# A change to a kernel

A Trainium2 kernel in raw Bass. Each change is traced through the code before it is run; then its result is given, and at the end why.

## The inputs

From the reference program:

~~~python
D_MODEL = 1024
BATCH = 1
SEQ = 512
DEPTH = 2
H_A = 8
D_A = 64
H_I = 4
D_I = 64
TOPK_MAX = 256
H_B = 4
D_B = 64
D_FF = 2816
CONV_W = 3
PLE_DIM = 256
ROPE_THETA = 10000.0
Q_BLOCK = 128
EPS = 1e-6
W_A = H_A * D_A
W_B = H_B * 2 * D_B
N_IN = W_A + D_A + D_A + H_I * D_I + D_I + H_I + 2 * (H_B * 2 * D_B) + W_B + 2 * D_MODEL
N_MEM = 256
MIX_WIDTH = D_MODEL
N_GROUPS = 4
GROUP_WIDTH = MIX_WIDTH // N_GROUPS
CONF_WIDTH = 31
HG_HEADS = 4
HG_DK = GROUP_WIDTH // HG_HEADS
HG_DV = GROUP_WIDTH // HG_HEADS
HG_CHUNK = 64
SC_WIDTH = 3
MLA_HEADS = 4
MLA_NOPE = 64
MLA_ROPE = 32
MLA_V = GROUP_WIDTH // MLA_HEADS
MLA_Q_LORA = 256
MLA_KV_LORA = 128
ROPE_BASE = 10000.0
XA_HEADS = 4
XA_HEAD_DIM = 64
D_FF_2 = -(-8 * D_MODEL // (3 * 256)) * 256
A_COLS = 2 * GROUP_WIDTH
B_COLS = 5 * GROUP_WIDTH
C_COLS = 3 * GROUP_WIDTH
D_COLS = MLA_Q_LORA + MLA_KV_LORA + MLA_ROPE
IN_COLS = A_COLS + B_COLS + C_COLS + D_COLS
_drawn_inputs = setup_inputs
def setup_inputs(seed=0):
    out = dict(first_inputs(seed))
    for name, value in second_inputs(seed + 1).items():
        if name != "x":
            out[name + "_2"] = value
    return out
def setup_inputs(seed=0):
    import zlib
    import numpy as np
    out = dict(_drawn_inputs(seed))
    spreads = {}
    factors = {'g_qa': 5.93,
     'g_ka': 5.137,
     'g_ple_norm': 3.36,
     'g_mix_2': 4.262,
     'a_dw_b_2': 6.914,
     'a_ln_g_2': 8.0,
     'a_ln_b_2': 8.0,
     'h_onorm_g_2': 8.0,
     'c_dw_b_2': 8.0,
     'm_qa_g_2': 8.0,
     'm_kva_g_2': 8.0,
     'm_qn_g_2': 8.0,
     'm_kn_g_2': 8.0,
     'g_branch_2': 7.024,
     'g_xq_2': 8.0,
     'g_mem_2': 8.0,
     'x_qn_g_2': 8.0,
     'x_kn_g_2': 8.0,
     'g_ffn_2': 8.0}
    for name, (base, spread) in spreads.items():
        noise = np.random.default_rng([zlib.crc32(name.encode()), seed]).standard_normal(out[name].shape)
        drawn = base * np.exp(spread * noise) if base else spread * noise
        out[name] = __import__('jax').numpy.asarray(drawn.astype(out[name].dtype))
    for name, factor in factors.items():
        out[name] = (out[name] * factor).astype(out[name].dtype)
    return out
~~~

## The kernel

This version passes the check below. Parts that the changes do not touch are left out, as marked.

~~~python
import numpy as np
import concourse.bass as bass
from concourse import mybir
F32 = mybir.dt.float32
F32R = mybir.dt.float32r
I32 = mybir.dt.int32
U8 = mybir.dt.uint8
ALU = mybir.AluOpType
ACT = mybir.ActivationFunctionType
LOG_EXP = "natural_log_exp_and_others"
AX = mybir.AxisListType
P = 128
SEQ = 512
NT = SEQ // P
# ... lines 15 to 27 left out
def tiles_first():
    qa, ka, va, qi, ki, wi = 0, 512, 576, 640, 896, 960
    qb, kb, vb, ga, gb = 964, 1476, 1988, 2500, 3524
# ... lines 31 to 53 left out
def column_tile(w, cols):
    k = w.shape[0] // P
    return w[:, cols].reshape(k, P, len(cols)).transpose(1, 0, 2).reshape(P, -1)
# ... lines 57 to 60 left out
def pack_first(w_in, w_branch_a, w_branch_b, w_out, w_up, w_down, w_ple_gate, w_ple_proj):
    out = []
    for l in range(DEPTH):
        tiles = []
# ... lines 65 to 91 left out
        out.append(np.stack([padded(t) for t in tiles]))
# ... lines 93 to 97 left out
        self.at, self.n = {}, 0
    def add(self, name, width):
        self.at[name] = (self.n, self.n + width)
# ... lines 101 to 103 left out
for _n, _w in (("g_mix", KC), ("g_ffn", KC), ("g_ple", KC), ("g_qa", 1), ("g_ka", 1), ("g_qb", 1), ("g_kb", 1),
               ("g_sub", 1), ("conv_w", 3 * 2 * FC), ("conv_b", 2 * FC), ("lam_q1", 64), ("lam_k1", 64),
               ("lam_q2", 64), ("lam_k2", 64), ("lam_init", 2)):
    FIRST_SMALL.add(_n, _w)
def pack_first_small(g_mix, g_ffn, g_ple, g_qa, g_ka, g_qb, g_kb, g_sub, conv_w, conv_b, lam):
    out = np.zeros((DEPTH, P, FIRST_SMALL.n), np.float32)
    def put(l, name, v):
        a, b = FIRST_SMALL.at[name]
        out[l, :, a:b] = v
# ... lines 113 to 136 left out
def pack_second(w_in, wuq, wukv, w_out, x_wq, x_wkv, x_wo, w13, w2):
    out = []
    for l in range(DEPTH):
        tiles = []
        for cols in tiles_second():
            if cols[0] is None:
                w = np.zeros((D, len(cols)), np.float32)
                w[:, 64:] = w_in[l][:, cols[64:]]
# ... lines 145 to 151 stand in the diff
            tiles.append(column_tile(x_wkv[l], k_cols[c * P:(c + 1) * P]))
        for c in range(KC):
            tiles.append(column_tile(w_out[l], list(range(c * P, c * P + P))))
# ... lines 155 to 164 left out
        for c, n in DOWN_ORDER:
            a, b = K_SPLIT[n]
            tiles.append(column_tile(w2[l][a * P:b * P], list(range(c * P, c * P + P))))
        assert len(tiles) == SECOND_TILES
        out.append(np.stack([padded(t) for t in tiles]))
    return np.stack(out)
# ... lines 171 to 177 stand in the diff
    out = np.zeros((DEPTH, P, SECOND_SMALL.n), np.float32)
    def put(l, name, v):
        a, b = SECOND_SMALL.at[name]
        out[l, : v.shape[0], a:b] = v
    for l in range(DEPTH):
        for name, v in (("g_mix", g_mix), ("g_branch", g_branch), ("g_xq", g_xq), ("g_mem", g_mem), ("g_ffn", g_ffn),
                        ("a_b", a_b), ("ln_g", ln_g), ("ln_b", ln_b), ("onorm", onorm), ("c_b", c_b), ("qa_g", qa_g),
                        ("kva_g", kva_g)):
            put(l, name, columns(v[l]))
        put(l, "a_w", np.concatenate([columns(a_w[l, j]) for j in range(31)], 1))
# ... lines 188 to 201 stand in the diff
    def put(name, v):
        a, b = CONST.at[name]
        c[:, a:b] = v
# ... lines 205 to 207 left out
    rot = np.zeros((64, 64), np.float32)
# ... lines 209 to 213 left out
    causal[:, SEQ - P:] = np.where(np.arange(P)[None, :] <= np.arange(P)[:, None], 0.0, -MASKED)
    put("causal", causal)
    inv = np.float32(1.0) / np.power(np.float32(10000.0), np.arange(0, 64, 2, dtype=np.float32) / np.float32(64))
# ... lines 217 to 229 stand in the diff
    return c
LEVELS = [64, 32, 16, 8, 4, 2, 1]
# ... lines 232 to 235 left out
        same = (i[:, None] // (2 * m)) == (i[None, :] // (2 * m))
# ... lines 237 to 259 left out
        self.sem, self.raw, self.high, self.low, self.tiles, self.total = sem, raw, high, low, tiles, len(tiles)
# ... lines 261 to 290 left out
def product(pe, acc, lhs, rhs, first, last):
    pe.matmul(acc, lhs[0], rhs[1], start=first, stop=False)
    pe.matmul(acc, lhs[1], rhs[0], start=False, stop=False)
    return pe.matmul(acc, lhs[0], rhs[0], start=False, stop=last)
def part(pair, *index):
    return pair[0][index], pair[1][index]
class Norms:
    def __init__(self, sem, items, roots, banks, eps):
        self.sem, self.items, self.roots, self.banks, self.eps = sem, items, roots, banks, eps
        self.ends, n = [], 0
        for it in items:
# ... lines 302 to 307 left out
        sem, n = self.sem, 0
# ... lines 309 to 316 left out
        for i, it in enumerate(self.items):
# ... lines 318 to 329 left out
        sem, n = self.sem, 0
        for i, it in enumerate(self.items):
# ... lines 332 to 340 left out
            pe.matmul(self.banks[i % 2][0:p, 0:w], it["ones"][0:p, 0:p], sq, start=True, stop=True).then_inc(sem("norm_summed"), 1)
# ... lines 342 to 346 left out
        sem, sq = self.sem, self.items[i]["squares"]
# ... lines 348 to 355 left out
        sem = self.sem
# ... lines 357 to 359 left out
        for i, it in enumerate(self.items):
# ... lines 361 to 385 left out
        self.sem, self.name, self.xs, self.gain, self.pairs, self.acc, self.squares = sem, name, xs, gain, pairs, acc, squares
# ... lines 387 to 406 left out
    def total(self, pe, bank, ones, carried=False):
        if not carried:
            pe.wait_ge(self.sig("added"), KC - 1)
        pe.matmul(bank, ones, self.acc, start=True, stop=True).then_inc(self.sig("total"), 1)
    def rstd(self, act, out, bank, eps):
        act.wait_ge(self.sig("total"), 1)
        act.activation(out, bank, ACT.Ln, scale=1.0 / D, bias=eps).then_inc(self.sig("log"), 1)
        act.wait_ge(self.sig("log"), 1)
        act.activation(out, out, ACT.Exp, scale=-0.5).then_inc(self.sig("rstd"), 1)
# ... lines 416 to 418 left out
    def __init__(self, dve, sem, scores, top8, work, done=0, announced=False):
        self.dve, self.sem, self.scores, self.top8, self.work, self.done, self.steps = dve, sem, scores, top8, work, done, 0
# ... lines 421 to 444 left out
def build(nc, x_in, w1, small1, const_in, p_in, w2, small2, masks_in, mem_in, pos_in, out):
    sem = Semaphores(nc)
# ... lines 447 to 451 left out
    S = sb("slots", [P, SLOTS, SEQ])
# ... lines 453 to 456 left out
    const = sb("const", [P, CONST.n])
    small = sb("small", [P, max(FIRST_SMALL.n, SECOND_SMALL.n)])
    tmp_at = -(-nc.sbuf_base // 32) * 32
    tmp = sb("tmp", [P, 10, SEQ])
    TR = twin("tmp_r", tmp_at, [P, 10, SEQ])
    pt_at = -(-nc.sbuf_base // 32) * 32
    PT = sb("PT", [P, 2, NT, SEQ])
# ... lines 464 to 472 left out
    col = sb("col", [P, 64])
    rs = sb("rs", [P, SEQ])
    gains = sb("gains", [P, 2 * DEPTH * KC])
    banks = [nc.alloc_psum_tensor(f"bank{i}", [P, SEQ], F32) for i in range(8)]
    def cst(name):
        a, b = CONST.at[name]
        return const[:, a:b]
# ... lines 480 to 482 left out
    def s2(name, i=0, n=1):
        a, _ = SECOND_SMALL.at[name]
        return small[:, a + i:a + i + n]
    eps = cst("eps")
# ... lines 487 to 513 left out
        two = []
# ... lines 515 to 524 left out
    def one(heads, maps, scale, q, k, width, bias, v, m_out, out_of, n_blocks, causal, neg_lambda=None, query_col=None, out_free=None):
        return dict(heads=heads, maps=maps, scale=scale, q=q, k=k, width=width, bias=bias, v=v, m_out=m_out, out_of=out_of, n_blocks=n_blocks,
                    causal=causal, neg_lambda=neg_lambda, query_col=query_col, out_free=out_free)
    def attention_work(*kinds, side_act=None, side_dve=None, side_pool=None, side_pe=None):
        units, first, heads = [], [0], []
# ... lines 530 to 535 left out
        N = len(units)
# ... lines 537 to 582 left out
                    mm.then_inc(sem("pv_done"), 2)
# ... lines 584 to 589 left out
                    mm.then_inc(sem("pv_done"), 1)
# ... lines 591 to 622 left out
                        act.wait_ge(sem("pv_done"), g - 1)
# ... lines 624 to 629 left out
                    act.wait_ge(sem("pv_done"), g + 1)
# ... lines 631 to 647 left out
                            dve.tensor_tensor_reduce(tmp[:, LOGIT + s % 4, 0:width(n)], banks[s % 4][:, 0:width(n)], a["bias"](i),
                                                     1.0, -2 * MASKED, ALU.add, ALU.min, st(0, s)).then_inc(sem("max_ready"), 1)
# ... lines 650 to 653 left out
                            dve.tensor_scalar(st(1, s), st(0, s), a["query_col"](h, i), -1.0, ALU.mult, ALU.mult).then_inc(sem("neg_ready"), 1)
                        else:
                            dve.tensor_scalar(st(1, s), st(0, s), -a["scale"], None, ALU.mult).then_inc(sem("neg_ready"), 1)
# ... lines 657 to 693 left out
    def attention(weights, prefetch, work, before=None, first_act=None):
# ... lines 695 to 772 left out
    def first_project(layer, weights, prep):
# ... lines 774 to 777 left out
        XG, SQ, RS, T1, T2 = 0, 2, 4, 6, 8
# ... lines 779 to 798 left out
        with nc.Block() as block:
            @block.sync
            def _(sp):
                sp.dma_start(small[:, 0:FIRST_SMALL.n], small1[layer]).then_inc(sem("load_small"), 16)
                weights.load(sp, base + EARLY + PARTS)
            @block.tensor
            def _(pe):
                def evacuated(j):
                    pe.wait_ge(sem("xg_ready"), j + 1)
                    if normed(j):
                        pe.wait_ge(sem("square_ready"), nth(j) + 1)
# ... lines 810 to 816 left out
                        pe.wait_ge(sem("sin_done"), j)
                    pe.matmul(banks[2][:, :], cst("rot"), tmp[:, XG + j % 2, :], start=True, stop=True).then_inc(sem("rotated"), 1)
# ... lines 819 to 822 left out
                        pe.matmul(banks[3][:, :], cst("heads"), tmp[:, SQ + n % 2, :], start=True, stop=True).then_inc(sem("head_sum"), 1)
# ... lines 824 to 827 left out
                        pe.wait_ge(sem("rope_done"), 3)
# ... lines 829 to 863 left out
                pe.wait_ge(sem("sin_done"), NR)
# ... lines 865 to 867 left out
                act.wait_ge(sem("load_small"), 16)
# ... lines 869 to 871 left out
                        act.wait_ge(sem("rotated"), j - 1)
                        act.wait_ge(sem("cos_done"), j - 1)
                    gain = rope[j][1]
                    act.activation(tmp[:, XG + j % 2, :], bank_of(j)[:, :], ACT.Copy, scale=s1(gain) if gain else 1.0).then_inc(sem("xg_ready"), 1)
# ... lines 876 to 878 left out
                            act.wait_ge(sem("head_sum"), n - 1)
                        act.activation(tmp[:, SQ + n % 2, :], bank_of(j)[:, :], ACT.Square).then_inc(sem("square_ready"), 1)
# ... lines 881 to 924 left out
                dve.wait_ge(sem("load_small"), 16)
# ... lines 926 to 934 left out
                    dve.wait_ge(sem("rotated"), j + 1)
                    if j >= 2:
                        dve.wait_ge(sem("sum_done"), j - 1)
                    dve.tensor_tensor(tmp[:, T2 + j % 2, :], banks[2][:, :], cst("sin"), ALU.mult).then_inc(sem("sin_done"), 1)
                    if normed(j):
                        n = nth(j)
                        dve.wait_ge(sem("head_sum"), n + 1)
# ... lines 942 to 944 left out
                            dve.wait_ge(sem("rope_done"), j - 1)
# ... lines 946 to 952 left out
                        dve.wait_ge(sem("sum_done"), j + 1)
                        if query(j):
                            dve.scalar_tensor_tensor(out, T3[j % 2], -0.125, r, ALU.mult, ALU.mult).then_inc(sem("rope_done"), 1)
                        else:
                            dve.tensor_tensor(out, T3[j % 2], r, ALU.mult).then_inc(sem("rope_done"), 1)
                    elif rope[j][0] == KI:
                        dve.wait_ge(prep.sig("rstd"), 1)
                        dve.wait_ge(sem("sum_done"), j + 1)
# ... lines 961 to 1031 left out
    def first_attentions(layer, weights):
        base = layer * FIRST_TILES + EARLY
        UB, N = 4 * NT, 12 * NT
# ... lines 1035 to 1421 left out
    CQ, CKV, KR, G, GA, GB, XIN, TAP_A = 48, 50, 51, 52, 52, 54, 54, 56
    Y, SCANNED, MQ, MK, MV = 8, 40, 16, 20, 40
    LATENT = [pair(24, 27), pair(25, 14), pair(26, 15)]
    LATENT_SQ, LATENT_R = (16, 17, 18), (19, 20)
    G_MAX, G_DIF, G_EXP, G_SUM, G_INV, LOW, ONE_LOW = 0, 4, 12, 20, 24, 28, 32
    QUERY_R, EPS96 = 36, 54
    B_R, DEVIATION, KEY_R = 36, 44, (45, 46, 47, 38)
    NL = len(LEVELS)
    PAD = 15
    def second_mixer(layer, weights, prep):
# ... lines 1432 to 1439 left out
        N = len(places)
        SIGN, SIGP = K, Q_B
        Vn = tmp[:, 0:4, :].rearrange("p a n -> p (a n)").rearrange("p (d b e) -> p d b e", d=2, b=NT)
        OFF = [tmp[:, 4:8, :].rearrange("p a n -> p (a n)"), wide(K)]
# ... lines 1444 to 1454 stand in the diff
        HALVES_AFTER = {13: 1, 14: 1, 15: 1, 16: 1, 17: 1, 18: 1, 19: 2, 20: 2, 21: 2, 22: 2, 23: 2}
        def bank_of(j):
# ... lines 1457 to 1479 left out
        with nc.Block() as block:
# ... lines 1481 to 1485 left out
            def _(pe):
                def tile(j):
                    if j >= 4:
                        pe.wait_ge(sem("evacuated"), j - 1)
                    p = 96 if j == AT_KR else P
                    dense(pe, weights, bank_of(j)[0:p, :], u_all, cols=p)
# ... lines 1492 to 1524 left out
                def off_scores(c):
# ... lines 1526 to 1531 left out
                    for second, at, k, q in blocks:
                        for e in range(2):
                            r = slice(64 * e, 64 * e + 64)
                            mm = pe.matmul(banks[2 + 2 * e + second][:, at:at + P], k[r, :], q[r, :], start=True, stop=True)
                    mm.then_inc(sem("off_scored"), 1)
                def scan_values(c):
# ... lines 1538 to 1543 stand in the diff
                    for j in range(NT):
                        w = (NT - 1 - j) * P
# ... lines 1546 to 1557 left out
                    mm.then_inc(sem("pv_done"), 2)
# ... lines 1559 to 1564 left out
                        score(lv, half)
                pe.wait_ge(sem("evacuated"), N)
# ... lines 1567 to 1572 stand in the diff
                        pe.matmul(banks[0][:, :], cst("ones"), S[:, LATENT_SQ[0], :], start=True, stop=False)
                        mm = pe.matmul(banks[0][:, :], cst("ones"), S[:, LATENT_SQ[1], :], start=False, stop=True)
# ... lines 1575 to 1580 left out
                    scan_values(c)
                wq = weights.next(pe)
# ... lines 1583 to 1645 stand in the diff
                    m = 2 ** (lv - 1)
                    for hd in range(4 * half, 4 * half + 4):
# ... lines 1648 to 1654 left out
                def rest(lv):
                    m = 2 ** (lv - 2)
                    if lv >= 2:
                        act.wait_ge(sem("q_level"), lv - 1)
# ... lines 1659 to 1665 left out
                        act.activation(twos(wide(q_of(lv)), m)[:, :, 0, :], twos(wide(q_of(lv - 1)), m)[:, :, 0, :], ACT.Copy).then_inc(sem("q_rest"), 1)
                        act.activation(twos(wide(k_of(lv)), m)[:, :, 1, :], twos(wide(k_of(lv - 1)), m)[:, :, 1, :], ACT.Copy).then_inc(sem("k_rest"), 1)
                prep.rstd(act, rs[:, :], banks[5][:, :], eps)
                for j in range(N):
# ... lines 1670 to 1681 left out
                    if j == AT_V + 3:
                        for n in range(4):
                            act.wait_ge(sem("v_turned"), n + 1)
                            d, half = n // 2, n % 2
                            act.activation(Vn[:, d, 2 * half:2 * half + 2, :], banks[2 + n][:, :].rearrange("p (b e) -> p b e", b=2), ACT.Copy).then_inc(sem("v_ready"), 1)
                    if j == AT_GA + 2:
                        for c in range(2):
                            act.wait_ge(sem("evacuated"), AT_GA + c + 1)
# ... lines 1690 to 1696 left out
                for c, slot in enumerate((CQ, CQ + 1, CKV)):
                    act.wait_ge(sem("tile_done"), base + N)
                    act.activation(S[:, LATENT_SQ[c], :], S[:, slot, :], ACT.Square).then_inc(sem("latent_square"), 1)
                def off_copies(c):
                    act.wait_ge(sem("off_scored"), c + 1)
                    if c >= 2:
                        act.wait_ge(sem("pv_done"), 2 * (c - 1))
                    for e in range(2):
                        for second in range(2):
                            at = 1024 * e + 384 * second
                            act.activation(OFF[c % 2][:, at:at + 384], banks[2 + 2 * e + second][:, 0:384], ACT.Copy).then_inc(sem("off_ready"), 1)
                off_copies(0)
                for i, features in ((0, 256), (1, P)):
                    act.wait_ge(sem("latent_sum"), i + 1)
                    act.activation(S[:, LATENT_R[i], :], banks[i][:, :], ACT.Ln, scale=1.0 / features, bias=eps).then_inc(sem("latent_log"), 1)
# ... lines 1712 to 1780 stand in the diff
                n = [0]
                taps_done = [0]
# ... lines 1783 to 1787 left out
                def evacuate(j):
                    lo, hi = (64, 96) if j == AT_KR else (0, P)
                    dve.wait_ge(sem("tile_done"), base + j + 1)
                    dve.tensor_tensor(places[j], bank_of(j)[lo:hi, :], rs[lo:hi, :], ALU.mult).then_inc(sem("evacuated"), 1)
# ... lines 1792 to 1803 left out
                def row_product(n, by, ready, count):
                    dve.wait_ge(sem(ready), count)
                    dve.wait_ge(sem("evacuated"), (AT_A, AT_A + 1, AT_GC, AT_GC + 1)[n] + 1)
# ... lines 1807 to 1886 left out
                dve.wait_ge(sem("q_level"), LAST)
                dve.wait_ge(sem("q_rest"), NL)
# ... lines 1889 to 1894 stand in the diff
                    for slot, g in (((CQ, s2("qa_g", 0)), (CQ + 1, s2("qa_g", 1))), ((CKV, s2("kva_g")),))[i]:
                        dve.scalar_tensor_tensor(S[:, slot, :], S[:, slot, :], g, r, ALU.mult, ALU.mult).then_inc(sem("latent_out"), 1)
                for i, slot in enumerate((CQ, CQ + 1, CKV)):
                    dve.wait_ge(sem("latent_high"), i + 1)
                    dve.tensor_tensor(LATENT[i][1], S[:, slot, :], LATENT[i][0].bitcast(F32), ALU.subtract).then_inc(sem("latent_low"), 1)
# ... lines 1900 to 1902 left out
                for c in range(2):
                    dve.wait_ge(sem("tap_c"), 5 + c)
                    y = S[:, Y + 4 + c, :]
                    dve.tensor_tensor(y, S[:, GB + c, :], y, ALU.mult).then_inc(sem("branch_c"), 1)
# ... lines 1907 to 1927 stand in the diff
                    pool.wait_ge(sem("a_scored"), 8 * (lv - 1))
                    if lv == 1:
                        pool.wait_ge(sem("forget"), 4)
                        pool.wait_ge(sem("reversed"), 2)
                        pool.tensor_tensor(wide(q_of(1)), wide(Q), wide(F), ALU.mult).then_inc(sem("q_level"), 1)
# ... lines 1933 to 1937 left out
                    pool.wait_ge(sem("q_level"), lv - 1)
                    pool.tensor_tensor(twos(wide(q_of(lv)), m)[:, :, 1, :], twos(wide(q_of(lv - 1)), m)[:, :, 1, :],
                                       spread(total_of(m), 0, m), ALU.mult).then_inc(sem("q_level"), 1)
                pool.memset(PT[:, :, :, :], 0.0).then_inc(sem("zeroed"), 1)
                for j in range(N):
                    weights.split_low(pool, base + j + 3)
                    if AT_Q <= j < AT_Q + 2 or AT_V <= j < AT_V + 2:
                        s_ = (Q + j - AT_Q) if j < AT_V else (V + j - AT_V)
                        pool.wait_ge(sem("evacuated"), j + 1)
                        pool.tensor_copy(S[:, s_ + 2, :], S[:, s_, ::-1]).then_inc(sem("reversed"), 1)
                    if j == AT_V + 2:
                        query_level(1)
# ... lines 1950 to 1963 stand in the diff
    XK, XV, XQ, XO, XO_HIGH, XO_LOW = 53, 54, 55, 36, 38, 40
    MEM_R = 52
    def memory_prep():
# ... lines 1967 to 1969 left out
        return Prep(sem, "mem", [half(MEM_RAW, c) for c in range(KC)], [s2("g_mem", c) for c in range(KC)], parts,
                    S[:, MEM_SQ, 0:MEM], [half(MEM_SQ + 1, c) for c in range(2)])
    def second_attention(layer, weights, memory):
# ... lines 1973 to 1975 left out
        def first_act(act):
            for slot in (DEVIATION, B_R, B_R + 1):
                act.activation(S[:, slot, :], S[:, slot, :], ACT.Exp, scale=-0.5).then_inc(sem("late_rstd"), 1)
# ... lines 1979 to 1994 left out
        def side_dve(dve, step, place):
            if place == "end" and step in (3, 4):
# ... lines 1997 to 1999 left out
                dve.tensor_tensor(a, a, S[:, DEVIATION, :], ALU.mult).then_inc(sem("standard"), 1)
            if place == "end" and step in (5, 6):
                c = step - 5
                y = S[:, Y + 2 + c, :]
                dve.scalar_tensor_tensor(y, y, s2("onorm", c), S[:, B_R + c, :], ALU.mult, ALU.mult).then_inc(sem("b_normed"), 1)
# ... lines 2005 to 2012 left out
        def side_pool(pool, n):
            if n in (8, 10):
# ... lines 2015 to 2017 left out
                pool.tensor_tensor(y, y, S[:, G + c, :], ALU.mult).then_inc(sem("branch_b"), 1)
            if n in (12, 14):
                weights.split_low(pool, base + n // 2 - 5)
        attention(weights, base + 3, attention_work(one(
# ... lines 2022 to 2028 stand in the diff
        out_at = base + 2
# ... lines 2030 to 2035 left out
        hq = Prep(sem, "hq", xs, [s2("g_xq", c) for c in range(KC)], u_all, PT[:, 1, 0, :], [PT[:, 1, 1, :], PT[:, 1, 2, :]])
        hf = Prep(sem, "hf", xs, [s2("g_ffn", c) for c in range(KC)], u_all, tmp[:, 4, :], [tmp[:, i, :] for i in (5, 2, 0, 1, 3, 8, 9)])
        E64 = PT[:, 1, 3, :]
        E64_MEM = PT[:, 0, 2, 0:MEM]
        K_SQ, K_R = PT[:, 0, 0, :], PT[:, 0, 1, :]
# ... lines 2041 to 2048 left out
        def side_act(act, step):
            if step == 2 * NT + 6:
                act.wait_ge(sem("out_ready"), 2)
                act.activation(R[XO_HIGH][:, :], S[:, XO, :], ACT.Copy).then_inc(sem("o_high"), 1)
# ... lines 2053 to 2067 left out
        with nc.Block() as block:
# ... lines 2069 to 2077 left out
            def _(pe):
# ... lines 2079 to 2084 left out
                def key_tile(c):
                    dense(pe, weights, banks[2][:, c * MEM:c * MEM + MEM], memory.pairs)
# ... lines 2087 to 2382 left out
~~~

## The check

Each version is built for the chip and then run in the instruction-level simulator with its race detector on. The run must end, and the outputs must be finite and agree with the reference within bounds. A version can fail by a data race, a semaphore race, a deadlock, NaN or inf, wrong values, a read of memory that it has not written, or a refusal by the build. The simulator fills memory that was never written with NaN and refuses most reads of bytes that still belong to an earlier tile.

## Change 1, to the kernel above

~~~diff
--- before.py
+++ after.py
@@ -145,7 +145,8 @@
                 tiles.append(column_tile(w, list(range(len(cols)))))
             else:
                 tiles.append(column_tile(w_in[l], cols))
-        tiles.append(column_tile(wuq[l], list(range(384))))
+        q_cols = [96 * h + d for h in range(4) for d in range(64)] + [96 * h + 64 + d for h in range(4) for d in range(32)]
+        tiles.append(column_tile(wuq[l], q_cols))
         k_cols = [h * P + d for h in range(4) for d in range(64)]
         tiles.append(column_tile(wukv[l], k_cols + [c + 64 for c in k_cols]))
         for c in range(2):
@@ -171,7 +172,7 @@
 SECOND_SMALL = Names()
 for _n, _w in (("g_mix", KC), ("g_branch", KC), ("g_xq", KC), ("g_mem", KC), ("g_ffn", KC), ("a_w", 62), ("a_b", 2),
                ("ln_g", 2), ("ln_b", 2), ("gamma", 8), ("second_layer", 1), ("onorm", 2), ("c_w", 6), ("c_b", 2),
-               ("qa_g", 2), ("kva_g", 1), ("qn_g", 1), ("kn_g", 1), ("x_qn", 1), ("x_kn", 1)):
+               ("qa_g", 2), ("kva_g", 1), ("qn_n", 1), ("qn_r", 1), ("kn_n", 1), ("kn_r", 1), ("x_qn", 1), ("x_kn", 1)):
     SECOND_SMALL.add(_n, _w)
 def pack_second_small(g_mix, g_branch, g_xq, g_mem, g_ffn, a_w, a_b, ln_g, ln_b, gamma, onorm, c_w, c_b, qa_g, kva_g,
                       qn_g, kn_g, x_qn, x_kn):
@@ -188,14 +189,15 @@
         put(l, "c_w", np.concatenate([columns(c_w[l, j]) for j in range(3)], 1))
         put(l, "gamma", np.concatenate([columns(gamma[d, m]) for m in range(DEPTH) for d in range(2)], 1))
         put(l, "second_layer", np.full((P, 1), float(l), np.float32))
-        put(l, "qn_g", qn_g[l][:, None])
-        put(l, "kn_g", kn_g[l][:, None])
+        for name, v in (("qn", qn_g), ("kn", kn_g)):
+            put(l, name + "_n", np.tile(v[l][:64], 2)[:, None])
+            put(l, name + "_r", np.tile(v[l][64:], 4)[:, None])
         for name, v in (("x_qn", x_qn), ("x_kn", x_kn)):
             put(l, name, np.concatenate([v[l], v[l]])[:, None])
     return out
 CONST = Names()
 for _n, _w in (("ident", P), ("ones", P), ("heads", P), ("rot", P), ("causal", SEQ), ("cos", SEQ), ("sin", SEQ),
-               ("rot_mla", 96), ("inv", 1), ("eps", 1), ("half_pi", 1)):
+               ("rot_mla", P), ("per_head", 12), ("inv", 1), ("eps", 1), ("half_pi", 1)):
     CONST.add(_n, _w)
 def constants():
     c = np.zeros((P, CONST.n), np.float32)
@@ -217,13 +219,17 @@
     ang = (np.arange(SEQ, dtype=np.float32)[:, None] * inv[None, :]).astype(np.float32).astype(np.float64)
     put("cos", np.tile(np.cos(ang).T, (4, 1)))
     put("sin", np.tile(np.sin(ang).T, (4, 1)))
-    rot = np.zeros((P, 96), np.float32)
-    inv2 = np.zeros((P, 1), np.float32)
-    inv2[64:80, 0] = inv2[80:96, 0] = np.power(np.float32(10000.0), -np.arange(0, 32, 2, dtype=np.float32) / np.float32(32))
+    rot = np.zeros((32, 32), np.float32)
     for d in range(16):
-        rot[64 + 16 + d, 64 + d] = -1.0
-        rot[64 + d, 64 + 16 + d] = 1.0
-    put("rot_mla", rot)
+        rot[16 + d, d] = -1.0
+        rot[d, 16 + d] = 1.0
+    inv2 = np.tile(np.power(np.float32(10000.0), -np.arange(0, 32, 2, dtype=np.float32) / np.float32(32)), 8)[:, None]
+    per_head = np.zeros((P, 12), np.float32)
+    for h in range(4):
+        per_head[64 * (h % 2):64 * (h % 2) + 64, 4 * (h // 2) + h] = 1.0
+        per_head[32 * h:32 * h + 32, 8 + h] = 1.0
+    put("per_head", per_head)
+    put("rot_mla", np.kron(np.eye(4), rot))
     put("inv", inv2)
     put("eps", EPS)
     put("half_pi", np.pi / 2)
@@ -1444,11 +1450,12 @@
         K0, Q3 = tmp[:, 8, :].rearrange("p (c n) -> p c n", c=4), tmp[:, 9, :].rearrange("p (c n) -> p c n", c=4)
         PTf = PT[:, :, :, :].rearrange("p a b n -> p (a b) n")
         totals = S[:, V:V + 4, :].rearrange("p a n -> p (a n)")
-        ROWS = slice(0, 96)
-        rot = const[ROWS, CONST.at["rot_mla"][0]:CONST.at["rot_mla"][1]]
-        cos, sin = cst("cos")[ROWS, :], cst("sin")[ROWS, :]
-        XG, SQ, RS, T1, T2 = 0, 2, 4, 6, 8
-        jobs = [("q", h) for h in range(4)] + [("k", h) for h in range(4)]
+        KR_ROWS = slice(64, 96)
+        KRG, KR_T1, KR_T2 = 21, 22, 23
+        Q_SQ, XGR, T1, T2, K_SQ = (0, 1, 2), 3, 4, 5, 6
+        NOPE_BANK, KEY_BANK, SUM_BANK = (banks[0], banks[4]), (banks[2], banks[3]), (banks[0], banks[4])
+        def half_rows(h):
+            return slice(64 * (h % 2), 64 * (h % 2) + 64)
         MASKED_LEVELS = 5
         LAST = NL + 1
         HALVES = [(lv, half) for lv in range(NL + 1) for half in range(2)]
@@ -1538,6 +1545,8 @@
                     d = c // 2
                     bank = banks[(6, 7, 0, 1)[c]]
                     pe.wait_ge(sem("off_ready"), 4 * c + 4)
+                    if c == 1:
+                        pe.wait_ge(sem("kr_sin"), 1)
                     if c == 2:
                         pe.wait_ge(sem("latent_log"), 2)
                     at = 0
@@ -1567,6 +1576,8 @@
                 copied(pe, 8 * (NL + 1) - 1)
                 pe.wait_ge(sem("far_scaled"), 8)
                 off_scores(0)
+                pe.wait_ge(sem("kr_gained"), 1)
+                pe.matmul(banks[7][KR_ROWS, :], cst("rot_mla")[KR_ROWS, 64:96], S[KR_ROWS, KRG, :], start=True, stop=True).then_inc(sem("kr_rotated"), 1)
                 for i in range(2):
                     pe.wait_ge(sem("latent_square"), 2 + i)
                     if i == 0:
@@ -1583,63 +1594,57 @@
                 wkv = weights.next(pe)
                 pe.wait_ge(sem("scan_out"), 4)
                 pe.wait_ge(sem("latent_low"), 3)
-                def branch_b_sums():
-                    for c in range(2):
-                        pe.wait_ge(sem("b_square"), c + 1)
-                        pe.matmul(banks[6 + c][:, :], cst("heads"), PT[:, 0, c, :], start=True, stop=True).then_inc(sem("b_sum"), 1)
-                def mean():
-                    pe.wait_ge(sem("b_root"), 2)
-                    for c in range(2):
-                        pe.wait_ge(sem("tap_a"), 61 + c)
-                        mm = pe.matmul(banks[6][:, :], cst("ones"), S[:, TAP_A + c, :], start=(c == 0), stop=(c == 1))
-                    mm.then_inc(sem("mean_summed"), 1)
-                def variance():
-                    for c in range(2):
-                        pe.wait_ge(sem("centered_square"), c + 1)
-                        mm = pe.matmul(banks[7][:, :], cst("ones"), PT[:, 0, 2 + c, :], start=(c == 0), stop=(c == 1))
-                    mm.then_inc(sem("var_summed"), 1)
-                for j in range(len(jobs) + 1):
-                    if j < len(jobs):
-                        kind, h = jobs[j]
-                        if kind == "q":
-                            if j >= 2:
-                                pe.wait_ge(sem("square_ready"), j - 1)
-                        elif h % 2 == 0:
-                            pe.wait_ge(sem("square_ready"), 3 + h // 2)
-                        if kind == "q":
-                            for k in range(2):
-                                mm = product(pe, banks[j % 2][0:96, :], part(wq, slice(None), slice(k * 384 + 96 * h, k * 384 + 96 * h + 96)),
-                                             LATENT[k], k == 0, k == 1)
-                            mm.then_inc(sem("projected"), 1)
-                        elif h % 2 == 0:
-                            mm = product(pe, banks[h // 2][:, :], part(wkv, slice(None), slice(64 * h, 64 * h + P)), LATENT[2], True, True)
-                            mm.then_inc(sem("projected"), 2)
-                    if j >= 1:
-                        n = j - 1
-                        pe.wait_ge(sem("square_ready"), n + 1)
-                        if n >= 1:
-                            pe.wait_ge(sem("sin_done"), n)
-                        pe.matmul(banks[2][ROWS, :], rot, tmp[ROWS, XG + n % 2, :], start=True, stop=True).then_inc(sem("rotated"), 1)
-                        if n < 4:
-                            for b in range(NT):
-                                mm = pe.matmul(banks[3][:, 4 * n + b:4 * n + b + 1], tmp[ROWS, SQ + n % 2, b * P:b * P + P], cst("ones")[ROWS, 0:1],
-                                               start=True, stop=True)
-                            mm.then_inc(sem("head_sum"), 1)
-                        else:
-                            pe.wait_ge(sem("head_root"), n - 3)
-                            pe.matmul(banks[3][ROWS, :], cst("ones")[ROWS, 0:96], tmp[ROWS, SQ + n % 2, :], start=True, stop=True).then_inc(sem("head_sum"), 1)
-                    if j == 3:
-                        branch_b_sums()
-                    if j == 5:
-                        mean()
-                    if j == 7:
-                        variance()
+                def query_tile(n, bank):
+                    for k in range(2):
+                        mm = product(pe, bank[:, :], part(wq, slice(None), slice(k * 384 + n * P, k * 384 + n * P + P)), LATENT[k], k == 0, k == 1)
+                    mm.then_inc(sem("projected"), 1)
+                def key_tile(n):
+                    product(pe, KEY_BANK[n][:, :], part(wkv, slice(None), slice(n * P, n * P + P)), LATENT[2], True, True).then_inc(sem("projected"), 1)
+                def key_sum(h):
+                    pe.wait_ge(sem("kr_square"), 4)
+                    pe.wait_ge(sem("key_square"), h + 1)
+                    if h >= 2:
+                        pe.wait_ge(sem("key_log"), h - 1)
+                    pe.matmul(SUM_BANK[h % 2][:, :], cst("ones")[0:96, :], tmp[0:96, K_SQ + h, :], start=True, stop=True).then_inc(sem("key_sum"), 1)
+                key_tile(0)
+                query_tile(2, banks[1])
+                query_tile(0, NOPE_BANK[0])
+                key_tile(1)
+                query_tile(1, NOPE_BANK[1])
                 for i in range(NT):
-                    mm = product(pe, banks[4 + i // 2][:, (i % 2) * 256:(i % 2) * 256 + 256], part(LATENT[2], slice(None), slice(i * P, i * P + P)),
+                    mm = product(pe, banks[5 + i // 2][:, (i % 2) * 256:(i % 2) * 256 + 256], part(LATENT[2], slice(None), slice(i * P, i * P + P)),
                                  part(wkv, slice(None), slice(256, 512)), True, True)
                 mm.then_inc(sem("v_projected"), 1)
+                for c in range(2):
+                    pe.wait_ge(sem("tap_a"), 61 + c)
+                    mm = pe.matmul(banks[7][:, :], cst("ones"), S[:, TAP_A + c, :], start=(c == 0), stop=(c == 1))
+                mm.then_inc(sem("mean_summed"), 1)
+                pe.wait_ge(sem("xg_ready"), 1)
+                pe.wait_ge(sem("q_square"), 1)
+                pe.matmul(banks[1][:, :], cst("rot_mla"), tmp[:, XGR, :], start=True, stop=True).then_inc(sem("rotated"), 1)
+                pe.wait_ge(sem("q_copied"), 2)
+                pe.wait_ge(sem("q_square"), 2)
+                key_sum(0)
+                pe.wait_ge(sem("q_copied"), 4)
+                pe.wait_ge(sem("q_square"), 3)
+                key_sum(1)
+                pe.wait_ge(sem("sin_done"), 1)
+                for b in range(NT):
+                    for n in range(3):
+                        mm = pe.matmul(banks[1][:, 4 * b:4 * b + 4], tmp[:, Q_SQ[n], b * P:b * P + P], cst("per_head")[:, 4 * n:4 * n + 4],
+                                       start=(n == 0), stop=(n == 2))
+                mm.then_inc(sem("query_sum"), 1)
+                key_sum(2)
+                key_sum(3)
                 pe.wait_ge(sem("v_evac"), 2)
                 pe.sem_inc(sem("tile_done"), 2)
+                for c in range(2):
+                    pe.wait_ge(sem("b_square"), c + 1)
+                    pe.matmul(banks[5 + c][:, :], cst("heads"), PT[:, 0, c, :], start=True, stop=True).then_inc(sem("b_sum"), 1)
+                for c in range(2):
+                    pe.wait_ge(sem("centered_square"), c + 1)
+                    mm = pe.matmul(banks[7][:, :], cst("ones"), PT[:, 0, 2 + c, :], start=(c == 0), stop=(c == 1))
+                mm.then_inc(sem("var_summed"), 1)
             @block.scalar
             def _(act):
                 def plain_copies(lv, half):
@@ -1712,69 +1717,65 @@
                 for i in range(2):
                     act.wait_ge(sem("latent_log"), i + 1)
                     act.activation(S[:, LATENT_R[i], :], S[:, LATENT_R[i], :], ACT.Exp, scale=-0.5).then_inc(sem("latent_rstd"), 1)
-                for c in range(1, 4):
-                    off_copies(c)
+                off_copies(1)
+                for c in range(2):
+                    act.wait_ge(sem("evacuated"), N - 1 + c)
+                    act.activation(S[:, G + c, :], S[:, G + c, :], ACT.Silu).then_inc(sem("silu_g"), 1)
+                off_copies(2)
+                act.preload_act_table_set(LOG_EXP)
+                off_copies(3)
                 for i, slot in enumerate((CQ, CQ + 1, CKV)):
                     act.wait_ge(sem("latent_out"), i + 1)
                     act.activation(LATENT[i][0], S[:, slot, :], ACT.Copy).then_inc(sem("latent_high"), 1)
                 for c in range(4):
                     act.wait_ge(sem("pv_done"), 2 * c + 2)
                     act.activation(S[:, SCANNED + c, :], banks[(6, 7, 0, 1)[c]][:, :], ACT.Copy).then_inc(sem("scan_out"), 1)
-                def head(j):
-                    kind, h = jobs[j]
-                    act.wait_ge(sem("projected"), j + 1)
-                    if j >= 2:
-                        act.wait_ge(sem("head_sum"), j - 1)
-                        act.wait_ge(sem("cos_done"), j - 1)
-                    g = s2("qn_g" if kind == "q" else "kn_g")
-                    kb = banks[h // 2][64 * (h % 2):64 * (h % 2) + 64, :]
-                    if kind == "q":
-                        act.activation(tmp[ROWS, XG + j % 2, :], banks[j % 2][ROWS, :], ACT.Copy, scale=g[ROWS, :]).then_inc(sem("xg_ready"), 2)
-                        act.activation(tmp[ROWS, SQ + j % 2, :], banks[j % 2][ROWS, :], ACT.Square).then_inc(sem("square_ready"), 1)
-                    else:
-                        act.activation(tmp[0:64, XG + j % 2, :], kb, ACT.Copy, scale=g[0:64, :]).then_inc(sem("xg_ready"), 1)
-                        act.activation(tmp[64:96, XG + j % 2, :], S[64:96, KR, :], ACT.Copy, scale=g[64:96, :]).then_inc(sem("xg_ready"), 1)
-                        act.activation(tmp[64:96, SQ + j % 2, :], S[64:96, KR, :], ACT.Square).then_inc(sem("kr_square"), 1)
-                        act.activation(tmp[0:64, SQ + j % 2, :], kb, ACT.Square).then_inc(sem("square_ready"), 1)
-                def key_root(n):
-                    act.wait_ge(sem("head_sum"), n + 1)
-                    act.activation(S[ROWS, KEY_R[n - 4], :], banks[3][ROWS, :], ACT.Ln, scale=1.0 / 96, bias=eps[ROWS, :]).then_inc(sem("head_root"), 1)
-                for j in range(len(jobs)):
-                    head(j)
-                    if j == 0:
-                        for c in range(2):
-                            act.wait_ge(sem("both"), c + 1)
-                            act.activation(PT[:, 0, c, :], S[:, Y + 2 + c, :], ACT.Square).then_inc(sem("b_square"), 1)
-                    if j == 2:
-                        for c in range(2):
-                            act.wait_ge(sem("evacuated"), N - 1 + c)
-                            act.activation(S[:, G + c, :], S[:, G + c, :], ACT.Silu).then_inc(sem("silu_g"), 1)
-                        act.preload_act_table_set(LOG_EXP)
-                    if j == 4:
-                        act.wait_ge(sem("head_sum"), 4)
-                        act.wait_ge(sem("eps_ready"), 1)
-                        act.activation(col[:, QUERY_R:QUERY_R + 16], banks[3][:, 0:16], ACT.Ln, bias=col[:, EPS96:EPS96 + 1]).then_inc(sem("head_root"), 1)
-                        for c in range(2):
-                            act.wait_ge(sem("b_sum"), c + 1)
-                            act.activation(S[:, B_R + c, :], banks[6 + c][:, :], ACT.Ln, scale=1.0 / 64, bias=eps).then_inc(sem("b_root"), 1)
-                    if j >= 5:
-                        key_root(j - 1)
-                    if j == 6:
-                        for c in range(2):
-                            act.wait_ge(sem("centered"), c + 1)
-                            act.activation(PT[:, 0, 2 + c, :], S[:, TAP_A + c, :], ACT.Square).then_inc(sem("centered_square"), 1)
-                    if j == 7:
-                        act.wait_ge(sem("var_summed"), 1)
-                        act.activation(S[:, DEVIATION, :], banks[7][:, :], ACT.Ln, scale=1.0 / 256, bias=eps).then_inc(sem("deviation"), 1)
-                key_root(len(jobs) - 1)
-                act.wait_ge(sem("head_root"), 5)
-                for h in range(4):
-                    r = S[ROWS, KEY_R[h], :]
+                def key_squares(n):
+                    act.wait_ge(sem("projected"), (1, 4)[n])
+                    for h in (2 * n, 2 * n + 1):
+                        act.activation(tmp[0:64, K_SQ + h, :], KEY_BANK[n][half_rows(h), :], ACT.Square).then_inc(sem("key_square"), 1)
+                def query_nope(n):
+                    act.wait_ge(sem("projected"), (3, 5)[n])
+                    for h in (2 * n, 2 * n + 1):
+                        r = half_rows(h)
+                        act.activation(S[0:64, MQ + h, :], NOPE_BANK[n][r, :], ACT.Copy, scale=s2("qn_n")[r, :]).then_inc(sem("q_copied"), 1)
+                    act.activation(tmp[:, Q_SQ[n], :], NOPE_BANK[n][:, :], ACT.Square).then_inc(sem("q_square"), 1)
+                def key_root(h):
+                    r = S[:, KEY_R[h], :]
+                    act.wait_ge(sem("key_sum"), h + 1)
+                    act.activation(r, SUM_BANK[h % 2][:, :], ACT.Ln, scale=1.0 / 96, bias=eps).then_inc(sem("key_log"), 1)
+                    act.wait_ge(sem("key_log"), h + 1)
                     act.activation(r, r, ACT.Exp, scale=-0.5).then_inc(sem("key_rstd"), 1)
-                act.activation(col[:, QUERY_R:QUERY_R + 16], col[:, QUERY_R:QUERY_R + 16], ACT.Exp, scale=-0.5).then_inc(sem("query_rstd"), 1)
+                key_squares(0)
+                act.wait_ge(sem("projected"), 2)
+                act.activation(tmp[:, XGR, :], banks[1][:, :], ACT.Copy, scale=s2("qn_r")).then_inc(sem("xg_ready"), 1)
+                act.activation(tmp[:, Q_SQ[2], :], banks[1][:, :], ACT.Square).then_inc(sem("q_square"), 1)
+                query_nope(0)
+                query_nope(1)
+                key_squares(1)
+                key_root(0)
+                for c in range(2):
+                    act.wait_ge(sem("both"), c + 1)
+                    act.activation(PT[:, 0, c, :], S[:, Y + 2 + c, :], ACT.Square).then_inc(sem("b_square"), 1)
                 act.wait_ge(sem("v_projected"), 1)
                 for n in range(2):
-                    act.activation(S[:, MV + n, :], banks[4 + n][:, :], ACT.Copy).then_inc(sem("v_evac"), 1)
+                    act.activation(S[:, MV + n, :], banks[5 + n][:, :], ACT.Copy).then_inc(sem("v_evac"), 1)
+                key_root(1)
+                for c in range(2):
+                    act.wait_ge(sem("centered"), c + 1)
+                    act.activation(PT[:, 0, 2 + c, :], S[:, TAP_A + c, :], ACT.Square).then_inc(sem("centered_square"), 1)
+                act.wait_ge(sem("query_sum"), 1)
+                act.wait_ge(sem("eps_ready"), 1)
+                act.activation(col[:, QUERY_R:QUERY_R + 16], banks[1][:, 0:16], ACT.Ln, bias=col[:, EPS96:EPS96 + 1]).then_inc(sem("query_log"), 1)
+                act.wait_ge(sem("query_log"), 1)
+                act.activation(col[:, QUERY_R:QUERY_R + 16], col[:, QUERY_R:QUERY_R + 16], ACT.Exp, scale=-0.5).then_inc(sem("query_rstd"), 1)
+                key_root(2)
+                key_root(3)
+                for c in range(2):
+                    act.wait_ge(sem("b_sum"), c + 1)
+                    act.activation(S[:, B_R + c, :], banks[5 + c][:, :], ACT.Ln, scale=1.0 / 64, bias=eps).then_inc(sem("b_root"), 1)
+                act.wait_ge(sem("var_summed"), 1)
+                act.activation(S[:, DEVIATION, :], banks[7][:, :], ACT.Ln, scale=1.0 / 256, bias=eps).then_inc(sem("deviation"), 1)
             @block.vector
             def _(dve):
                 gam = s2("gamma", 0, 8)
@@ -1889,6 +1890,8 @@
                 for c in range(4):
                     dve.tensor_scalar(K0[:, c, :], S[:, kt + c, 0:P], Dc[:, 4 * c + 1:4 * c + 2], None, ALU.mult).then_inc(sem("far_scaled"), 1)
                     dve.tensor_scalar(Q3[:, c, :], S[:, qh + c, 3 * P:], Dc[:, 4 * c + 2:4 * c + 3], None, ALU.mult).then_inc(sem("far_scaled"), 1)
+                dve.wait_ge(sem("kr_rotated"), 1)
+                dve.tensor_tensor(S[KR_ROWS, KR_T2, :], banks[7][KR_ROWS, :], cst("sin")[KR_ROWS, :], ALU.mult).then_inc(sem("kr_sin"), 1)
                 for i in range(2):
                     r = S[:, LATENT_R[i], :]
                     dve.wait_ge(sem("latent_rstd"), i + 1)
@@ -1907,21 +1910,28 @@
                 for c in range(2):
                     dve.wait_ge(sem("scan_out"), 3 + c)
                     dve.tensor_tensor(S[:, Y + 2 + c, :], S[:, SCANNED + c, :], S[:, SCANNED + 2 + c, ::-1], ALU.add).then_inc(sem("both"), 1)
-                for j, (kind, h) in enumerate(jobs):
-                    dve.wait_ge(sem("rotated"), j + 1)
-                    if j >= 2:
-                        dve.wait_ge(sem("sum_done"), j - 1)
-                    dve.tensor_tensor(tmp[ROWS, T2 + j % 2, :], banks[2][ROWS, :], sin, ALU.mult).then_inc(sem("sin_done"), 1)
-                    if j == 5:
-                        dve.wait_ge(sem("mean_summed"), 1)
-                        for c in range(2):
-                            a = S[:, TAP_A + c, :]
-                            dve.scalar_tensor_tensor(a, banks[6][:, :], -1.0 / 256, a, ALU.mult, ALU.add).then_inc(sem("centered"), 1)
+                dve.wait_ge(sem("mean_summed"), 1)
+                for c in range(2):
+                    a = S[:, TAP_A + c, :]
+                    dve.scalar_tensor_tensor(a, banks[7][:, :], -1.0 / 256, a, ALU.mult, ALU.add).then_inc(sem("centered"), 1)
+                dve.wait_ge(sem("rotated"), 1)
+                dve.tensor_tensor(tmp[:, T2, :], banks[1][:, :], cst("sin"), ALU.mult).then_inc(sem("sin_done"), 1)
                 assert taps_done[0] >= len(taps_a)
+                def key(h):
+                    r = half_rows(h)
+                    dve.wait_ge(sem("key_rstd"), h + 1)
+                    dve.scalar_tensor_tensor(S[0:64, MK + h, :], KEY_BANK[h // 2][r, :], s2("kn_n")[r, :], S[r, KEY_R[h], :],
+                                             ALU.mult, ALU.mult).then_inc(sem("key_done"), 1)
+                def query_rope(h):
+                    r = slice(32 * h, 32 * h + 32)
+                    dve.tensor_tensor(S[KR_ROWS, MQ + h, :], tmp[r, T1, :], tmp[r, T2, :], ALU.add).then_inc(sem("query_done"), 1)
+                key(0)
+                dve.wait_ge(sem("cos_done"), 1)
+                dve.wait_ge(sem("sin_done"), 1)
                 for h in range(4):
-                    dve.wait_ge(sem("key_rstd"), h + 1)
-                    dve.wait_ge(sem("sum_done"), 5 + h)
-                    dve.tensor_tensor(S[ROWS, MK + h, :], PT[ROWS, 1, h, :], S[ROWS, KEY_R[h], :], ALU.mult).then_inc(sem("rope_done"), 1)
+                    query_rope(h)
+                for h in range(1, 4):
+                    key(h)
             @block.gpsimd
             def _(pool):
                 def query_level(lv):
@@ -1950,14 +1960,28 @@
                     for lv, half in halves_after(j):
                         if half == 0 and lv >= 1:
                             query_level(lv + 1)
-                for j in range(len(jobs)):
-                    kind, h = jobs[j]
-                    pool.wait_ge(sem("xg_ready"), 2 * (j + 1))
-                    pool.tensor_tensor(tmp[ROWS, T1 + j % 2, :], tmp[ROWS, XG + j % 2, :], cos, ALU.mult).then_inc(sem("cos_done"), 1)
-                    pool.wait_ge(sem("cos_done"), j + 1)
-                    pool.wait_ge(sem("sin_done"), j + 1)
-                    o = S[ROWS, MQ + h, :] if kind == "q" else PT[ROWS, 1, h, :]
-                    pool.tensor_tensor(o, tmp[ROWS, T1 + j % 2, :], tmp[ROWS, T2 + j % 2, :], ALU.add).then_inc(sem("sum_done"), 1)
+                pool.wait_ge(sem("evacuated"), N)
+                pool.wait_ge(sem("load_small"), 16)
+                pool.wait_ge(sem("q_level"), LAST)
+                kr, krg, kr_t1, kr_t2 = (S[KR_ROWS, n, :] for n in (KR, KRG, KR_T1, KR_T2))
+                pool.tensor_scalar(krg, kr, s2("kn_r")[KR_ROWS, :], 1.0, ALU.mult, ALU.mult).then_inc(sem("kr_gained"), 1)
+                pool.wait_ge(sem("kr_gained"), 1)
+                pool.tensor_tensor(kr_t1, krg, cst("cos")[KR_ROWS, :], ALU.mult).then_inc(sem("kr_cos"), 1)
+                pool.wait_ge(sem("kr_cos"), 1)
+                pool.wait_ge(sem("kr_sin"), 1)
+                pool.tensor_tensor(rs[KR_ROWS, :], kr_t1, kr_t2, ALU.add).then_inc(sem("kr_roped"), 1)
+                pool.wait_ge(sem("off_scored"), 4)
+                for h in (2, 3, 0, 1):
+                    if h == 0:
+                        pool.wait_ge(sem("pv_done"), 6)
+                    pool.tensor_tensor(tmp[KR_ROWS, K_SQ + h, :], kr, kr, ALU.mult).then_inc(sem("kr_square"), 1)
+                pool.wait_ge(sem("kr_square"), 4)
+                pool.wait_ge(sem("xg_ready"), 1)
+                pool.tensor_tensor(tmp[:, T1, :], tmp[:, XGR, :], cst("cos"), ALU.mult).then_inc(sem("cos_done"), 1)
+                pool.wait_ge(sem("cos_done"), 1)
+                for h in range(4):
+                    pool.wait_ge(sem("key_rstd"), h + 1)
+                    pool.tensor_tensor(S[KR_ROWS, MK + h, :], rs[KR_ROWS, :], S[KR_ROWS, KEY_R[h], :], ALU.mult).then_inc(sem("key_rope"), 1)
         sem.stage_end()
     MEM_RAW, MEM_HIGH, MEM_LOW, MEM_SQ = 24, 28, 32, 54
     CAT_HIGH, CAT_LOW = 36, 44
@@ -2022,7 +2046,7 @@
             4, 1, 96 ** -0.5, lambda h, m, i: S[0:96, MQ + h, i * P:i * P + P], lambda h, m, L: S[0:96, MK + h, 0:L],
             lambda i: SEQ, None, lambda h, j: S[:, MV + j // 2, (j % 2) * 256 + 64 * h:(j % 2) * 256 + 64 * h + 64], 64,
             lambda h: S[64 * (h % 2):64 * (h % 2) + 64, Y + 6 + h // 2, :], NT, False,
-            query_col=lambda h, i: col[:, QUERY_R + 4 * h + i:QUERY_R + 4 * h + i + 1]),
+            query_col=lambda h, i: col[:, QUERY_R + 4 * i + h:QUERY_R + 4 * i + h + 1]),
             side_act=side_act, side_dve=side_dve, side_pool=side_pool), before, first_act)
     def second_tail(layer, weights, memory, lead):
         base = weights.used
~~~

### Trace

1. Hunks in order.
 - `pack_second`: wuq columns become nope for heads 0..3 (256), then rope (128).
 - `SECOND_SMALL`: `qn_g`/`kn_g` split into `_n`/`_r`; packing tiled.
 - `CONST`: `rot_mla` goes 96→128, `per_head` 12 is new, `inv` has a new layout.
 - Mixer names: `KR_ROWS`, `KRG, KR_T1, KR_T2` = S slots 21..23, tmp slots 0..9, and banks 0 to 4.
 - PE: `kr_sin` wait in `scan_values(1)`, `kr_rotated` in bank 7, and a new projection, sum, mean and variance order.
 - ACT: Silu and table preload moved up; head loop replaced.
 - DVE: `kr_sin`, the means, `key`, `query_rope`.
 - Pool: key rope, squares, cos product, `key_rope`.
 - Attention: `query_col` index becomes 4*i+h.

2. Host layout. `query_tile(n)` takes columns `k*384 + n*P`: n=0 is heads 0,1 nope, n=1 is heads 2,3, n=2 is 32 rope rows per head. The stationary slice is 128 wide and 384 = 3*128. `key_tile(n)` takes wkv columns n*128, i.e. 64-wide nope of heads 2n, 2n+1, and values stay at 256:512. Gains: `qn_n` is tiled twice in 64s, `qn_r` four times in 32s. Rows 64:96 of `kn_r` hold g[64:96], matching KR at rows 64:96.

3. Rotation. `rot[16+d, d] = -1` gives out[d] = -x[16+d] under lhsT.T @ rhs, and kron repeats it per head. The slice [64:96, 64:96] is one 32x32 block. `inv` is 16 values tiled 8 times = 128 rows. Do cos/sin cover rows 96:128 for head 3? The lines that fill them in the second layers are left out; the 128-row `inv` suggests full rows but does not prove it.

4. Query sum. `banks[1][:, 4b:4b+4]` accumulates three matmuls against `per_head`: n=0 fills columns 0,1, n=1 fills 2,3, n=2 all four. Each `start` clears the bits of the whole bank, but the previous b group is already complete, so nothing is lost. Column = 4*b+h, which `QUERY_R + 4 * i + h` reads. EPS96 and the missing 1/96 are as before.

5. PE/ACT counts. `projected`: key 0 = 1, rope = 2, nope 0 = 3, key 1 = 4, nope 1 = 5. ACT waits 1, 2, 3, 5, then 4: right. `q_square`: rope 1, nope 0 2, nope 1 3. PE waits `xg_ready` 1 and `q_square` 1 before overwriting bank 1 with the rotation, and `sin_done` 1 before `query_sum` overwrites it.

6. Banks 0 and 4 are shared by nope queries and key sums. `key_sum(0)` follows `q_copied` 2 and `q_square` 2; `key_sum(1)` follows `q_copied` 4 and `q_square` 3. `key_sum(2)` waits `key_log` 1, `key_sum(3)` waits `key_log` 2. Earlier contents: scan results in 6, 7, 0, 1 are copied by `scan_out` 4; off scores in 2..5 by `off_ready` 16, waited in `scan_values(3)`. All precede the new products.

7. Bank 7 early. Can `kr_rotated` hit pending score data? `copied(pe, 8 * (NL + 1) - 1)` stands before it; its body is left out. `scan_values(1)` used bank 7 later with only an `off_ready` wait added, so the bank appears free here. The scan then waits `kr_sin` 1, which closes the DVE read. Mean writes bank 7 after `scan_out` 4; variance writes it after `centered_square` 1 and, earlier on PE, `sin_done` 1, which DVE gives after both `centered`.

8. Banks 5, 6: values are projected, `v_evac` 2 is waited, then `b_sum` writes. ACT writes S 40, 41 (MV = SCANNED) only after waiting `both` 2, so DVE's reads of those slots are over.

9. tmp. Vn is 0:4, OFF[0] is 4:8, K0/Q3 are 8, 9. ACT writes any tmp slot only after `pv_done` 8. Pool squares go to 8, 9 after `off_scored` 4 (last readers of K0, Q3) and to 6, 7 after `pv_done` 6 (scans 0 and 2 are OFF[0]'s readers). T1 follows `xg_ready`, T2 follows `rotated`. `key_sum` reads rows 0:64 from ACT (`key_square` h+1) and 64:96 from Pool (`kr_square` 4): every row is written.

10. S slots. 21..23 are written after `evacuated` N, which implies every dense tile is done. Their earlier owners are in left-out lines, though ACT writes neighbours 16..18 with only a `tile_done` wait. MQ 16..19: `latent_sum` 2 and `latent_out` 3 are waited by ACT before its writes. MK 20: LATENT_R[1] was last read before `latent_out`, upstream of `key_rstd`. KRG in 21 is read by PE before `kr_rotated`. ACT writes rows 0:64 and DVE rows 64:96 of MQ; DVE rows 0:64 and Pool rows 64:96 of MK: disjoint.

11. `rs[KR_ROWS]`: DVE evacuations read rs up to N, and Pool waits `evacuated` N. But nobody waits `kr_roped`; is Pool's own read in `key_rope` ordered? The Trainium skill's GPSIMD page says consecutive Pool instructions are no barrier between cores, but each core takes them in order and completion needs all eight. Pool waits `kr_square` 4 and later `cos_done` 1, both from instructions issued after the rs write. Their completion implies every core passed it; the read is also on the same partitions. Ordered.

12. DVE `key(h)`: input rows, gain and KEY_R share rows r; one tensor input is in PSUM, one in SBUF. KEY_R is now written on 128 rows by a 128-column sum, so rows 64:128 exist. `query_rope`: both SBUF inputs start at 32h, no quadrant mismatch. Pool operands are all in SBUF.

13. Deadlock. PE reaches the mean needing `tap_a` 62; the removed DVE loop held no taps, so they are emitted before it. ACT stops at `key_root(0)`, needing `kr_square` 4. That comes from Pool after `off_scored` 4, `pv_done` 6 and `kr_sin`, which DVE gives before the latent work. `kr_gained` needs only evacuation, `load_small` and levels. `key_root(1)` needs no `sin_done`. `query_sum` needs DVE sin, which needs mean and rotation, both earlier. `b_sum` and variance come last on both sides. No cycle.

14. Tables. Silu now comes after the latent Exp and before `preload_act_table_set(LOG_EXP)`; only copies, squares, Ln and Exp follow. It waits `evacuated` N-1 and N, as before. tmp growth is nil; constants grow 44 words and small by at most 2.

15. Weighing. No fault is seen on the printed lines. The riskiest new access is the reuse of `rs` rows and S 21..23. `pool.wait_ge(sem("evacuated"), N)` closes the former against DVE, and `kr_square` 4 closes the Pool read. Left open are the unseen cos/sin fill and the owners of 21..23. The forecast is a pass.

Verdict before the run: it passes the check (chance of passing: 80 in 100).

### Result

The version passed the check. It also gave the right result on a Trainium2 chip.

## Why change 1 passed

A near version failed with a data race:

~~~text
RaceCondition: Serialization hazard (Pool instruction with Q7 core 4 reading SBUF partitions 64-79 then Pool instruction with Q7 core 0 reading SBUF partitions 64-79): the earlier instruction is Pool instruction #565 and engine Pool is only synchronized with Pool instructions through #563 when the current instruction issues; two Q7 cores both reading, or both writing, the same 16 SBUF partitions at the same time can corrupt data and hang the Pool engine (seen on trn2 hardware). Make the Pool engine wait for the earlier instruction's completion before it issues the current one.
Earlier instruction:
[cut]
~~~

From that version to this one:

~~~diff
--- before.py
+++ after.py
@@ -1963,4 +1963,5 @@
                 pool.wait_ge(sem("evacuated"), N)
                 pool.wait_ge(sem("load_small"), 16)
+                pool.wait_ge(sem("q_level"), LAST)
                 kr, krg, kr_t1, kr_t2 = (S[KR_ROWS, n, :] for n in (KR, KRG, KR_T1, KR_T2))
                 pool.tensor_scalar(krg, kr, s2("kn_r")[KR_ROWS, :], 1.0, ALU.mult, ALU.mult).then_inc(sem("kr_gained"), 1)
@@ -1975,7 +1976,8 @@
                         pool.wait_ge(sem("pv_done"), 6)
                     pool.tensor_tensor(tmp[KR_ROWS, K_SQ + h, :], kr, kr, ALU.mult).then_inc(sem("kr_square"), 1)
+                pool.wait_ge(sem("kr_square"), 4)
                 pool.wait_ge(sem("xg_ready"), 1)
                 pool.tensor_tensor(tmp[:, T1, :], tmp[:, XGR, :], cst("cos"), ALU.mult).then_inc(sem("cos_done"), 1)
-                pool.wait_ge(sem("kr_roped"), 1)
+                pool.wait_ge(sem("cos_done"), 1)
                 for h in range(4):
                     pool.wait_ge(sem("key_rstd"), h + 1)
~~~

Pool cores are counted from an operand's start partition (rule behind the message). The key-rope operands, `S[KR_ROWS, ...]`, start at 64, so core 0 serves 64-79. `query_level` and the `cos_done` product span all partitions, so core 4 serves 64-79 there. Issue order does not hold core 0 back, as the GPSIMD page says of consecutive Pool instructions.

Three waits keep the forms apart: `pool.wait_ge(sem("q_level"), LAST)` before `kr_gained`, `pool.wait_ge(sem("kr_square"), 4)` before the full-width product, and `pool.wait_ge(sem("cos_done"), 1)` before the `key_rope` multiplies.

The near version lacked all three. Its message has core 4 reading 64-79, then core 0: full width first, start 64 second. That fits the last `query_level` before `kr_gained`. #565 is not named, so the pair is likely this one. The near version's `kr_roped` wait covers an earlier instruction than the product. The reverse pair, squares then product, is closed by the `kr_square` wait; a run with only that wait missing was not run. The two-core hazard is real on trn2.

The trace in hindsight. No step decided it for the real reason. Step 11 weighed the right waits, `kr_square` 4 and `cos_done` 1, but only for the `rs` read, never for core numbering by start partition; `q_level` is credited nowhere as a Pool guard. Step 15's riskiest access was therefore not the real one.
Step 1, "banks 0 to 4": the named tuples cover 0, 2, 3 and 4; bank 1 is used separately.
Step 9, "ACT writes any tmp slot only after `pv_done` 8": `off_copies` writes tmp 4:8 and `v_ready` writes tmp 0:4 earlier; only the new writes come after.
Steps 3, 7 and 10 rested on left-out lines; the pass settles the cos/sin rows, bank 7 and slots 21..23 for this run.

To carry over. When a change puts Pool compute operands starting at partition 64 beside full-width ones, renumber the Q7 cores from each start partition and check that Pool waits for completion wherever two different cores touch the same 16 partitions.
